# A change to a kernel

A Trainium2 kernel in raw Bass. Each change is traced through the code before it is run; then its result is given, and at the end why.

## The inputs

From the reference program:

~~~python
D_MODEL = 1024
BATCH = 1
SEQ = 2048
DEPTH = 2
DEC_BATCH = 8
DEC_SEQ = 4
PAST_LEN = 1024
PAGE_SIZE = 128
N_A_LAYERS = DEPTH // 2
N_B_LAYERS = DEPTH - N_A_LAYERS
D_A = 2 * D_MODEL
POOL_WINDOWS = (2, 4, 8, 16)
N_POOL_GROUPS = len(POOL_WINDOWS)
G_A = D_A // N_POOL_GROUPS
POOL_BUF = max(POOL_WINDOWS) - 1
N_HEADS = 8
HEAD_DIM = D_MODEL // N_HEADS // 2
KD = 2 * HEAD_DIM
VD = 2 * HEAD_DIM
D_B = N_HEADS * VD
Q_BLOCK = 128
SCALE = HEAD_DIM ** -0.5
EPS = 1e-6
kernel_name = 'yoco_pool_diffattn_decode_step'
_drawn_inputs = setup_inputs
def setup_inputs(seed: int = 0) -> dict:
    key = jax.random.key(seed)
    ks = jax.random.split(key, 32)
    n_pages = PAST_LEN // PAGE_SIZE
    n_used = DEC_BATCH * n_pages
    n_pool = (n_used * 5) // 4
    nrm = jax.random.normal
    f32 = jnp.float32
    page_table = jax.random.permutation(ks[0], n_pool)[:n_used].astype(jnp.int32).reshape(DEC_BATCH, n_pages)
    return {
        'x_prompt': nrm(ks[1], (BATCH, SEQ, D_MODEL), f32),
        'x_sample': nrm(ks[2], (DEC_BATCH, DEC_SEQ, D_MODEL), f32),
        'cache_k': nrm(ks[3], (n_pool, PAGE_SIZE, N_HEADS, KD), f32),
        'cache_v': nrm(ks[4], (n_pool, PAGE_SIZE, N_HEADS, VD), f32),
        'state_pool': nrm(ks[5], (N_A_LAYERS, DEC_BATCH, POOL_BUF, D_A), f32),
        'page_table': page_table,
        'norm_a_g': 1.0 + 0.02 * nrm(ks[6], (N_A_LAYERS, D_MODEL), f32),
        'w_in_a': nrm(ks[7], (N_A_LAYERS, D_MODEL, 2 * D_A), f32) * D_MODEL ** -0.5,
        'w_map_a': nrm(ks[8], (N_A_LAYERS, N_POOL_GROUPS, G_A, G_A), f32) * G_A ** -0.5,
        'scale_a': 1.0 + 0.02 * nrm(ks[9], (N_A_LAYERS, D_A), f32),
        'w_out_a': nrm(ks[10], (N_A_LAYERS, D_A, D_MODEL), f32) * D_A ** -0.5,
        'norm_kv_g': 1.0 + 0.02 * nrm(ks[11], (D_MODEL,), f32),
        'w_kv': nrm(ks[12], (D_MODEL, N_HEADS * (KD + VD)), f32) * D_MODEL ** -0.5,
        'norm_b_g': 1.0 + 0.02 * nrm(ks[13], (N_B_LAYERS, D_MODEL), f32),
        'w_in_b': nrm(ks[14], (N_B_LAYERS, D_MODEL, 2 * D_B), f32) * D_MODEL ** -0.5,
        'lambda_q1': 0.1 * nrm(ks[15], (N_B_LAYERS, HEAD_DIM), f32),
        'lambda_k1': 0.1 * nrm(ks[16], (N_B_LAYERS, HEAD_DIM), f32),
        'lambda_q2': 0.1 * nrm(ks[17], (N_B_LAYERS, HEAD_DIM), f32),
        'lambda_k2': 0.1 * nrm(ks[18], (N_B_LAYERS, HEAD_DIM), f32),
        'subln_g': 1.0 + 0.02 * nrm(ks[19], (N_B_LAYERS, VD), f32),
        'w_out_b': nrm(ks[20], (N_B_LAYERS, D_B, D_MODEL), f32) * D_B ** -0.5,
        'norm_f_g': 1.0 + 0.02 * nrm(ks[21], (D_MODEL,), f32),
    }
def setup_inputs(seed=0):
    import zlib
    import numpy as np
    out = dict(_drawn_inputs(seed))
    spreads = {}
    factors = {'norm_a_g': 2.753,
     'scale_a': 5.222,
     'norm_kv_g': 2.834,
     'norm_b_g': 5.712,
     'lambda_q1': 2.794,
     'lambda_k1': 3.835,
     'lambda_q2': 2.983,
     'lambda_k2': 6.024,
     'subln_g': 8.0,
     'norm_f_g': 2.721}
    for name, (base, spread) in spreads.items():
        noise = np.random.default_rng([zlib.crc32(name.encode()), seed]).standard_normal(out[name].shape)
        drawn = base * np.exp(spread * noise) if base else spread * noise
        out[name] = __import__('jax').numpy.asarray(drawn.astype(out[name].dtype))
    for name, factor in factors.items():
        out[name] = (out[name] * factor).astype(out[name].dtype)
    return out
~~~

## The kernel

This version passes the check below. Parts that the changes do not touch are left out, as marked.

~~~python
import math
from contextlib import ExitStack
import numpy as np
import concourse.bass as bass
from concourse import mybir
ALU = mybir.AluOpType
ACT = mybir.ActivationFunctionType
F32 = mybir.dt.float32
F32R = mybir.dt.float32r
I32 = mybir.dt.int32
AX_X = mybir.AxisListType.X
ds = bass.ds
P = 128
EPS = 1e-6
class Chain:
    def __init__(self, engine, sem, base, steps=None):
        self.engine, self.sem, self.base, self.n, self.steps = engine, sem, base, 0, steps
# ... lines 18 to 27 left out
class Memory:
    def __init__(self, nc, ctx, part):
        self.nc, self.ctx, self.part, self.sems = nc, ctx, part, []
    def sb(self, name, shape, dt=F32):
        return self.ctx.enter_context(self.nc.sbuf_tensor(f"{self.part}_{name}", shape, dt))
    def ps(self, name, shape, dt=F32):
        return self.ctx.enter_context(self.nc.psum_tensor(f"{self.part}_{name}", shape, dt))
    def sem(self, name):
        s = self.ctx.enter_context(self.nc.semaphore(f"{self.part}_{name}"))
        self.sems.append(s)
        return s
# ... lines 39 to 52 left out
FIRST = max(WINDOWS)
WROW = len(DOUBLINGS) + 1 + FIRST
def setup(nc, D, K):
    NFB = K["stateT"].shape[1]
    rows = D["state_pool"].shape[1] * D["state_pool"].shape[2]
    with ExitStack() as ctx:
# ... lines 59 to 61 left out
        state_in, made, turned, taken, scale_in = (m.sem(n) for n in ("state_in", "made", "turned", "taken", "scale_in"))
# ... lines 63 to 70 left out
        def _(pool):
            ident, win = K["ident"], K["win"]
# ... lines 73 to 102 left out
def prep(nc, part, blocks, ident, xh, xl, gain, width):
    NB, KC = len(blocks), width // P
    with ExitStack() as ctx:
# ... lines 106 to 112 left out
        g_in, summed, stat, rooted, scaled, turned, hi, lo = (
# ... lines 114 to 169 left out
FREE = 1
# ... lines 171 to 179 left out
def pool_layer(nc, half, D, K, xh, xl, T, prompt, t0, carry_in, carry_out):
    KC = xh.shape[1]
    w_in, w_map = D["w_in_a"][0], D["w_map_a"][0]
    DA = w_in.shape[1] // 2
    NG = w_map.shape[0]
# ... lines 185 to 187 left out
    NB = D["state_pool"].shape[1]
    TS = sample // NB if sample else 0
    NCH = -(-T // 512)
    CW = T // NCH
    SEG = HIST + prompt + 1
    EW = SEG + (NB * (HIST + TS) if sample else 0)
    with ExitStack() as ctx:
# ... lines 195 to 203 left out
        first = m.sb("first", [P, FIRST])
# ... lines 205 to 214 left out
        def src(kind, g):
# ... lines 216 to 219 left out
        def _(sp):
            def load(kind, g):
                sp.dma_start(wst[kind][:, :, :], src(kind, g)).then_inc(w_in_sem[kind], 16)
            def store(g, j):
                sp.wait_ge(taken_dve, FREE + g * GC + j + 1)
                sp.dma_start(D["gatedT"][ds(g * GA + j * P, P), t0:t0 + T], gated[j % 2][:, :]
                             ).then_inc(out_sem[j % 2], 16)
# ... lines 227 to 251 left out
        def _(act):
# ... lines 253 to 259 left out
            def take(g, i):
# ... lines 261 to 283 left out
                new = a[:, full, rest:CW]
# ... lines 285 to 306 left out
        def _(dve):
# ... lines 308 to 345 left out
            def group(g, last):
                c = Chain(dve, seq, g * STEPS, STEPS)
                dve.wait_ge(pooled, FREE + g * GC)
# ... lines 349 to 359 left out
            dve.sem_inc(pooled, FREE)
            dve.sem_inc(taken_dve, FREE)
# ... lines 362 to 366 left out
        def _(pe):
            pe.sem_inc(mm, FREE)
            with pe.Fori(0, NG) as g:
                for i, (kind, j) in enumerate(UNITS):
                    pe.wait_ge(lo, g * NU + i + 1)
                    if kind == "m" and j == 0:
                        pe.wait_ge(pooled, FREE + g * GC + GC)
                    before = (i - 2) % NU
                    if UNITS[before][0] == "m":
                        pe.wait_ge(taken_dve, FREE + g * GC + (BY_DVE[before] if i >= 2 else 0))
                    else:
                        pe.wait_ge(taken_act, FREE + g * 2 * GC + (BY_ACT[before] if i >= 2 else 0))
# ... lines 379 to 385 left out
def tails(nc, D, K, new):
    NFB = K["tails"].shape[1]
    rows = HIST + new
    NB, TS = D["pool_sample"].shape[1], new // D["pool_sample"].shape[1]
    with ExitStack() as ctx:
# ... lines 391 to 393 left out
        turned, taken, out = m.sem("turned"), m.sem("taken"), m.sem("out")
        block = m.block()
        @block.tensor
        def _(pe):
            for q in range(NFB // 4):
                if q >= 2:
                    pe.wait_ge(taken, q - 1)
                for j in range(4):
                    x = pe.transpose(pt[q % 2][0:rows, j, :], K["tails"][:, 4 * q + j, :], K["ident"][:, :])
                x.then_inc(turned, 1)
        @block.vector
        def _(dve):
            for q in range(NFB // 4):
                dve.wait_ge(turned, q + 1)
                dve.tensor_copy(t[:, 4 * q * P:4 * (q + 1) * P].rearrange("r (j n) -> r j n", j=4),
                                pt[q % 2][0:rows, :, :]).then_inc(taken, 1)
        @block.sync
        def _(sp):
            n = 1
            sp.dma_start(D["pool_sample"][0, :, 0:HIST - TS, :], D["state_pool"][0, :, TS:HIST, :]).then_inc(out, 16)
            sp.wait_ge(taken, NFB // 4)
            sp.dma_start(D["pool_prompt"][0, 0], t[0:HIST, :]).then_inc(out, 16)
            for b in range(NB):
                sp.dma_start(D["pool_sample"][0, b, HIST - TS:HIST, :], t[HIST + TS * b:HIST + TS * (b + 1), :]).then_inc(out, 16)
            sp.wait_ge(out, 16 * (2 + NB))
def out_layer(nc, D, full, rest, rows_x):
    w = D["w_out_a"][0]
    KC, N = w.shape[0] // P, w.shape[1]
    LK = 2
    with ExitStack() as ctx:
# ... lines 424 to 431 left out
        w_sem, g_sem, x_sem, out_sem = ([m.sem(f"{n}{i}") for i in range(2)] for n in ("w_in", "g_in", "x_in", "out"))
        w_hi, w_lo, g_hi, g_lo, mm, added = (m.sem(n) for n in ("whi", "wlo", "ghi", "glo", "mm", "added"))
# ... lines 434 to 438 left out
        def _(sp):
            def load_g(b, s, n):
                sp.dma_start(gst[s][:, :, 0:n], gv[:, :, ds(b * P, n)]).then_inc(g_sem[s], 16)
            def load_x(b, s, n):
                src = D["x_prompt"][0, ds(b * P, n), :] if n == P else rows_x
                sp.dma_start(xs[s][0:n, :], src).then_inc(x_sem[s], 16)
# ... lines 445 to 452 left out
            def step(i, s, n):
                sp.wait_ge(added, 2 * i + s + 1)
                dst = D["x1"][ds((2 * i + s) * P, P), :]
                sp.dma_start(dst, xs[s][:, :]).then_inc(out_sem[s], 16)
                if n:
                    sp.wait_ge(g_lo, 2 * i + s + 1)
                    load_g(2 * i + s + 2, s, n)
                    sp.wait_ge(out_sem[s], 16 * i + 16)
                    load_x(2 * i + s + 2, s, n)
# ... lines 462 to 471 left out
        def _(act):
            def split(i, s, n):
# ... lines 474 to 476 left out
                act.activation(gh[s][:, :, 0:n], gst[s][:, :, 0:n], ACT.Copy).then_inc(g_hi, 1)
            for i in range(KC // LK):
                act.wait_ge(w_sem[i % 2], 16 * (i // 2) + 16)
                act.activation(wh[:, i * LK:(i + 1) * LK, :], wst[i % 2][:, :, :], ACT.Copy).then_inc(w_hi, 1)
# ... lines 481 to 487 left out
        def _(dve):
# ... lines 489 to 491 left out
            def add(i, s, n):
                dve.wait_ge(mm, 2 * i + s + 1)
                dve.wait_ge(x_sem[s], 16 * i + 16)
                dve.tensor_tensor(xs[s][0:n, :], acc[s][0:n, :], xs[s][0:n, :], ALU.add).then_inc(added, 1)
# ... lines 496 to 511 left out
        def _(pe):
            pe.wait_ge(w_lo, KC // LK)
            def product(i, s, n, waits=True):
# ... lines 515 to 517 left out
                for k in range(KC):
                    for c in range(N // 512):
                        cols = slice(c * 512, (c + 1) * 512)
# ... lines 521 to 529 left out
def project(nc, half, D, xh, xl, T, prompt, t0, gains):
    KC = xh.shape[1]
    full, rest = prompt // P, T - prompt
    NB = full + (1 if rest else 0)
    CN = 512
    kinds = [("k", D["w_kv"], 0, 0), ("v", D["w_kv"], 1, 0), ("q", D["w_in_b"][0], 0, 1), ("z", D["w_in_b"][0], 1, 1)]
    W = D["w_kv"].shape[1] // 2
    NI = W // CN
    units = [(i, kd) for i in range(NI) for kd in kinds]
    with ExitStack() as ctx:
# ... lines 540 to 543 left out
        NS = 5
        res = [m.sb(f"res{i}", [P, CN]) for i in range(NS)]
        acc = [m.ps(f"acc{i}", [P, CN]) for i in range(NS)]
        w_sem = [m.sem(f"w_in{i}") for i in range(2)]
        taken = [m.sem(f"taken{i}") for i in range(NS)]
        out_sem = [m.sem(f"out{i}") for i in range(NS)]
        hi, lo, mm = m.sem("hi"), m.sem("lo"), m.sem("mm")
# ... lines 551 to 553 left out
        HD = D["lambda_q1"].shape[1]
        dup = [m.sb(f"twice{i}", [P, 2 * CN]) for i in range(2)]
        dup_out = [m.sem(f"twice_out{i}") for i in range(2)]
        doubled = m.sem("doubled")
# ... lines 558 to 568 left out
        def dest(kd, i, b):
            name, cols = kd[0], slice(i * CN, (i + 1) * CN)
# ... lines 571 to 574 left out
        def _(sp):
            def load(u):
                i, kd = units[u]
                src = kd[1].rearrange("(k p) n -> p k n", p=P)[:, :, kd[2] * W + i * CN:kd[2] * W + (i + 1) * CN]
                sp.dma_start(wst[u % 2][:, :, :], src).then_inc(w_sem[u % 2], 16)
            load(0)
            for u, (i, kd) in enumerate(units):
# ... lines 582 to 585 left out
                for b in range(NB):
                    s, nth, n = slot[b]
                    _, _, d, stored = plan[u, b]
                    if stored:
                        sp.wait_ge(taken[s], FREE + u * per[s] + nth + 1)
# ... lines 591 to 601 left out
        def _(pool):
            for u, (i, kd) in enumerate(units):
                for b in range(NB):
# ... lines 605 to 608 left out
                    pool.wait_ge(taken[s], FREE + u * per[s] + nth + 1)
# ... lines 610 to 624 left out
        def _(act):
            def split(u):
# ... lines 627 to 630 left out
                for k in range(KC):
                    act.activation(wh[u % 2][:, k, :], wst[u % 2][:, k, :], ACT.Copy, scale=gain[:, k:k + 1]).then_inc(hi, 1)
            split(0)
            for u, (i, kd) in enumerate(units):
                if u + 1 < len(units):
                    split(u + 1)
                if kd[0] == "z":
                    for b in range(NB):
                        s, n = take(act, u, b)
                        act.activation(res[s][0:n, :], acc[s][0:n, :], ACT.Silu).then_inc(taken[s], 1)
        @block.vector
        def _(dve):
# ... lines 643 to 649 left out
            for u, (i, kd) in enumerate(units):
                if u + 1 < len(units):
                    split(u + 1)
                if kd[0] != "z":
                    for b in range(NB):
                        s, n = take(dve, u, b)
                        dve.tensor_copy(res[s][0:n, :], acc[s][0:n, :]).then_inc(taken[s], 1)
        @block.tensor
        def _(pe):
            for t in taken:
                pe.sem_inc(t, FREE)
            with pe.Fori(0, NI) as i:
                for j in range(len(kinds)):
                    u = i * len(kinds) + j
                    pe.wait_ge(lo, u * KC + KC)
                    for b in range(NB):
                        s, nth, n = slot[b]
                        pe.wait_ge(taken[s], FREE + u * per[s] + nth)
# ... lines 668 to 671 left out
def load_columns(nc, part, pairs):
    with ExitStack() as ctx:
        m = Memory(nc, ctx, part)
        landed = m.sem("landed")
# ... lines 676 to 682 left out
BIG = -1e30
QUAD = 4
def attention(nc, D, K, S, H, LAG=2):
    NB = S // P
    HD = K["HD"]
    VD = P
    SCALE = float(HD) ** -0.5
    CH = 1024
    NSC = LAG + 1
# ... lines 692 to 699 left out
    with ExitStack() as ctx:
# ... lines 701 to 705 left out
        bias = [m.sb(f"bias{i}", [P, S]) for i in range(2)]
# ... lines 707 to 709 left out
        low = [m.sb(f"lowest{i}", [P, 4]) for i in range(NSC)]
# ... lines 711 to 713 left out
        s_ps = [m.ps(f"s{i}", [P, CH]) for i in range(2)]
        t_ps = [m.ps(f"t{i}", [P, QUAD, P]) for i in range(2)]
        o_ps = m.ps("o", [P, VD])
        x_ps = m.ps("x", [P, 4, P])
        quad_in = [m.sem(f"kq_in{p}") for p in range(2)]
        v_sem = [m.sem(f"v_in{i}") for i in range(2)]
        out_sem = [m.sem(f"o_out{i}") for i in range(2)]
        (scored, reduced, expd, combined, turned, taken, applied, o_done, x_turned, x_hi, x_lo, seq, bias_ok) = (
            m.sem(n) for n in ("scored", "reduced", "expd", "combined", "turned", "taken", "applied", "o_done",
                               "x_turned", "x_hi", "x_lo", "seq", "bias_ok"))
        made, passed, pool_passed = m.sem("made"), m.sem("passed"), m.sem("pool_passed")
# ... lines 725 to 735 left out
        def _(sp):
# ... lines 737 to 746 left out
            for s in out_sem:
                sp.sem_inc(s, 16)
# ... lines 749 to 754 left out
            def head(h, last, a=0):
# ... lines 756 to 758 left out
                for p in range(NQ):
# ... lines 760 to 762 left out
                    sp.wait_ge(o_done, FREE + h * NB + (p + 1) * QUAD)
                    dst = D["o_rows"][p * QUAD * P:(p + 1) * QUAD * P, ds(h * P, P)].rearrange("(b p) n -> p b n", p=P)
                    sp.dma_start(dst, ost[p % 2][:, :, :]).then_inc(out_sem[p % 2], 16)
# ... lines 766 to 769 left out
        def _(pool):
            dist = sc[1][:, 0, :].bitcast(I32)
            slope0 = 2.0 ** (-8.0 / H) / SCALE
            pool.iota(dist, [[1, S]], base=P - S, channel_multiplier=-1).then_inc(made, 1)
            pool.wait_ge(made, 1)
            pool.tensor_scalar(bias[0][:, :], dist, slope0, None, ALU.mult).then_inc(made, 1)
            pool.wait_ge(made, 2)
            pool.affine_select(out=bias[0][:, :], in_=bias[0][:, :], compare_op=ALU.is_ge, fill=BIG, base=S - P,
                               pattern=[[-1, S]], channel_multiplier=1).then_inc(bias_ok, 1)
            def head(h, last, a=0):
# ... lines 780 to 782 left out
                pool.wait_ge(reduced, 2 + h * NCHK)
                pool.sem_inc(pool_passed, 1)
                pool.tensor_scalar(bias[1 - a][:, :], bias[a][:, :], 2.0 ** (-8.0 / H), None, ALU.mult).then_inc(bias_ok, 1)
            pairs(pool, head)
        @block.tensor
        def _(pe):
# ... lines 789 to 799 left out
            def score(h, a, qb, which):
                if qb == 0 and 0 in which:
                    pe.wait_ge(x_lo, h * NB + NB)
                for x in which:
                    c, k0, n = chunks[qb][x]
                    idx = first_chunk[qb] + x
                    out = s_ps[idx % 2]
                    pe.wait_ge(reduced, 2 + h * NCHK + idx - 1)
                    qc = hi[a][:, 2 + c, qb * P:(qb + 1) * P]
                    for o in range(0, n, 512):
                        w = min(512, n - o)
                        keys = slice(k0 + o, k0 + o + w)
                        pe.matmul(out[:, o:o + w], qc, hi[a][:, c, keys], start=True, stop=False)
                        last = pe.matmul(out[:, o:o + w], qc, kl[a][:, c, keys], start=False, stop=True)
                    last.then_inc(scored, 1)
            def turn(h, a, qb, g):
                idx = first_group[qb] + g
                if g == 0:
                    pe.wait_ge(combined, h * NB + qb + 1)
                pe.wait_ge(taken, 2 + h * NGRP + idx - 1)
                for kb in range(g * QUAD, min((g + 1) * QUAD, qb + 1)):
                    last = pe.transpose(t_ps[idx % 2][:, kb % QUAD, :], sc[(a * NB + qb) % NSC][:, 0, kb * P:(kb + 1) * P],
                                        K["ident"][:, :])
                last.then_inc(turned, 1)
            def apply(h, a, qb, g):
                idx = first_group[qb] + g
                pe.wait_ge(taken, 2 + h * NGRP + idx + 1)
                if g == 0:
                    pe.wait_ge(o_done, FREE + h * NB + qb)
                    if qb == 0:
                        pe.wait_ge(v_sem[a], 8 * (h - a) + 16)
                for kb in range(g * QUAD, min((g + 1) * QUAD, qb + 1)):
                    last = pe.matmul(o_ps[:, :], at[idx % 4][:, kb % QUAD, :], v[a][:, kb, :], start=kb == 0, stop=kb == qb)
                last.then_inc(applied, 1)
            def out_groups(h, a, qb, gs):
                gs = list(gs)
# ... lines 836 to 841 left out
            pe.sem_inc(taken, 2)
            pe.sem_inc(reduced, 2)
            pe.sem_inc(o_done, FREE)
# ... lines 845 to 847 left out
            def head(h, last, a=0):
                for qb in range(NB):
                    nx = len(chunks[qb])
                    score(h, a, qb, range(nx // 2))
# ... lines 852 to 857 left out
                    score(h, a, qb, range(nx // 2, nx))
# ... lines 859 to 867 left out
        def _(act):
            act.sem_inc(applied, QUAD)
            def exp(h, a, qb, c):
# ... lines 871 to 873 left out
                act.wait_ge(reduced, 2 + h * NCHK + first_chunk[qb] + last + 1)
                col = 2 * ((n - 1) // CH) + c
                act.activation(sc[s][:, c, 0:n], sc[s][:, c, 0:n], ACT.Exp, scale=-1.0, bias=low[s][:, col:col + 1],
                               accum_out=sums[s][:, c:c + 1]).then_inc(expd, 1)
            def take(h, a, qb, gs):
                for g in gs:
                    idx = first_group[qb] + g
                    n = min(QUAD, qb + 1 - g * QUAD)
                    act.wait_ge(turned, h * NGRP + idx + 1)
                    act.wait_ge(applied, QUAD + h * NGRP + idx - 3)
                    act.activation(at[idx % 4][:, 0:n, :], t_ps[idx % 2][:, 0:n, :], ACT.Copy).then_inc(taken, 1)
            def result(h, a, qb):
# ... lines 886 to 889 left out
                act.activation(ost[q % 2][:, qb % QUAD, :], o_ps[:, :], ACT.Copy,
                               scale=inv[(a * NB + qb) % NSC][:, 0:1]).then_inc(o_done, 1)
            def turned_kq(h, kb, s):
                act.wait_ge(x_turned, h * NB + kb + 1)
                act.activation(hi[s][:, :, kb * P:(kb + 1) * P], x_ps[:, :, :], ACT.Copy).then_inc(x_hi, 1)
# ... lines 895 to 919 left out
        def _(dve):
            def reduce(h, a, qb, which):
                s = (a * NB + qb) % NSC
                for x in which:
                    c, k0, n = chunks[qb][x]
                    idx = first_chunk[qb] + x
                    if x == 0 and not (a == 0 and qb < NSC):
                        b, q = divmod(a * NB + qb - NSC, NB)
                        dve.wait_ge(turned, (h - a + b) * NGRP + first_group[q + 1])
                    if qb == 0 and x == 0:
                        dve.wait_ge(bias_ok, h + 1)
                    ch = k0 // CH
                    if ch:
                        dve.wait_ge(reduced, 2 + h * NCHK + idx)
                    b0 = S - (qb + 1) * P + k0
                    dve.wait_ge(scored, h * NCHK + idx + 1)
                    dve.sem_inc(passed, 1)
                    dve.tensor_tensor_reduce(sc[s][:, c, k0:k0 + n], s_ps[idx % 2][:, 0:n], bias[a][:, b0:b0 + n], -SCALE,
                                             low[s][:, 2 * ch - 2 + c:2 * ch - 1 + c] if ch else -BIG, ALU.add, ALU.min,
                                             low[s][:, 2 * ch + c:2 * ch + c + 1]).then_inc(reduced, 1)
            def combine(h, a, qb):
# ... lines 941 to 944 left out
                if not (a == 0 and qb < NSC):
                    b, q = divmod(a * NB + qb - NSC, NB)
                    dve.wait_ge(o_done, FREE + (h - a + b) * NB + q + 1)
# ... lines 948 to 952 left out
                dve.scalar_tensor_tensor(out=sc[s][:, 0, 0:n], in0=sc[s][:, 1, 0:n], scalar=coef[s][:, 0:1],
                                         in1=sc[s][:, 0, 0:n], op0=ALU.mult, op1=ALU.add).then_inc(combined, 1)
            def split_kq(h, kb, s):
                blk = slice(kb * P, (kb + 1) * P)
# ... lines 957 to 963 left out
            def head(h, last, a=0):
                for qb in range(NB):
                    nx = len(chunks[qb])
                    back = state.pop(0) if state else None
                    reduce(h, a, qb, range(nx // 2))
# ... lines 969 to 972 left out
                    reduce(h, a, qb, range(nx // 2, nx))
# ... lines 974 to 980 left out
def constants_b(nc, D, K):
    HD = D["lambda_q1"].shape[1]
    K["HD"] = HD
    with ExitStack() as ctx:
# ... lines 985 to 988 left out
        v_in, seq, exped = m.sem("v_in"), m.sem("seq"), m.sem("exped")
# ... lines 990 to 997 left out
        def _(dve):
            dve.wait_ge(v_in, 80)
            for j in range(2):
                dve.tensor_tensor_reduce(junk[:, :], vec[2 * j][:, :], vec[2 * j + 1][:, :], 1.0, 0.0, ALU.mult, ALU.add,
                                         dot[:, j:j + 1]).then_inc(seq, 1)
                dve.wait_ge(seq, j + 1)
            dve.tensor_scalar(K["gain_v"][:, :], K["gain_v"][:, :], 1.0 - LAMBDA_INIT, None, ALU.mult)
            dve.wait_ge(exped, 1)
            dve.tensor_tensor(K["neglam"][:, :], ex[:, 1:2], ex[:, 0:1], ALU.subtract).then_inc(seq, 1)
            dve.wait_ge(seq, 3)
            dve.tensor_scalar(K["neglam"][:, :], K["neglam"][:, :], -LAMBDA_INIT, None, ALU.add)
        @block.scalar
        def _(act):
            act.wait_ge(seq, 2)
            act.activation(ex[:, :], dot[:, :], ACT.Exp).then_inc(exped, 1)
def sample_attention(nc, D, K, S, H, NB, TS):
    HD = K["HD"]
    R = NB * TS
    HR = H * TS
    ROWS = 2 * HR
    NPG, PG = D["page_table"].shape[1], D["cache_k"].shape[1]
    assert PG == P
    PAST = NPG * PG
    KEYS = PAST + TS
    SCALE = float(HD) ** -0.5
    GP = 4
    NG = NPG // GP
    HH = H // 2
    with ExitStack() as ctx:
        m = Memory(nc, ctx, "smp")
        table = m.sb("table", [1, NB * NPG], I32)
        qrow, krow = m.sb("q_rows", [R, H * P]), m.sb("k_rows", [R, H * P])
        vnew = m.sb("v_new", [TS, H * P])
        qT, kn = m.sb("qT", [P, H, R]), m.sb("k_newT", [P, H, R])
        qd = m.sb("q_diag", [P, H * (ROWS + TS)])
        kp, vp = m.sb("k_page", [P, NPG, H * P]), m.sb("v_page", [P, NPG, H * P])
        kT = [m.sb(f"kT{i}", [P, H, GP * P]) for i in range(NG)]
        bias, pr = m.sb("bias", [ROWS, KEYS]), m.sb("probs", [ROWS, KEYS])
        low = m.sb("lowest", [ROWS, NG + 1])
# ... lines 1037 to 1052 stand in the diff
        (made, seq, r_turned, r_taken, q_ready, turned, scored, reduced, expd, mixed, a_turned, a_taken, applied,
         o_taken, passed) = (m.sem(n) for n in (
             "made", "seq", "r_turned", "r_taken", "q_ready", "turned", "scored", "reduced", "expd", "mixed",
             "a_turned", "a_taken", "applied", "o_taken", "passed"))
        block = m.block()
        tab_src = D["page_table"].rearrange("(o b) g -> o (b g)", o=1)
        def load_page(eng, tab, cache, b, g, dst, sem):
            n = eng.value_load(tab[0:1, ds(b * NPG + g, 1)], min_val=0, max_val=cache.shape[0] - 1)
# ... lines 1061 to 1069 stand in the diff
            sp.wait_ge(tab_in, 16)
            def load_k(b, first=False):
                for g in range(NPG):
                    if not first:
                        sp.wait_ge(turned, (b - 1) * 2 * NPG + 2 * g + 2)
                    load_page(sp, table, D["cache_k"], b, g, kp, k_in)
            def load_v(b, first=False):
                if not first:
                    sp.wait_ge(applied, b)
                for g in range(NPG):
                    load_page(sp, table, D["cache_v"], b, g, vp, v_in)
                sp.dma_start(vnew[:, :], D["v_sample"][ds(b * TS, TS), :]).then_inc(vn_in, 16)
            load_k(0, True)
            load_k(1)
            load_v(0, True)
# ... lines 1085 to 1095 stand in the diff
            rv = rows[:, :].rearrange("r (c h t) -> r c h t", c=2, h=H)
            for h in range(H):
                x = pool.memset(rv[:, :, h, :], 2.0 ** (-8.0 * (h + 1) / H) / SCALE)
            x.then_inc(made, 1)
            ti = ints[:, 0:ROWS].rearrange("r (c t) -> r c t", t=TS)
            pool.iota(ti, [[0, 2 * H], [1, TS]], base=0, channel_multiplier=0).then_inc(made, 1)
            pool.wait_ge(made, 3)
            pool.tensor_copy(rowt[:, :], ints[:, 0:ROWS]).then_inc(made, 1)
            pool.wait_ge(made, 4)
            pool.iota(ints[:, :], [[1, KEYS]], base=-PAST, channel_multiplier=0).then_inc(made, 1)
            pool.wait_ge(made, 5)
            pool.tensor_copy(bias[:, :], ints[:, :]).then_inc(made, 1)
        @block.vector
        def _(dve):
            c = Chain(dve, seq, 0)
            ident = K["ident"]
            dve.sem_inc(taken[1], FREE)
            dve.sem_inc(reduced, FREE)
            dve.wait_ge(made, 6)
            for row, col in ((rowt, tcol), (rows, scol)):
                c.link(dve.tensor_tensor_reduce(row[:, :], row[:, :], ident[0:ROWS, 0:ROWS], 1.0, 0.0, ALU.mult, ALU.add,
                                                col[:, :]))
            c.link(dve.tensor_scalar(bias[:, :], bias[:, :], tcol[:, 0:1], scol[:, 0:1], ALU.subtract, ALU.mult))
            c.link(dve.tensor_scalar(mask[:, :], bias[:, PAST:KEYS], 0.0, BIG, ALU.is_gt, ALU.mult))
            c.link(dve.tensor_tensor(bias[:, PAST:KEYS], bias[:, PAST:KEYS], mask[:, :], ALU.add))
            c.link(dve.tensor_copy(sel[0:HR, :], ident[0:HR, 0:HR]))
            c.link(dve.tensor_copy(sel[HR:ROWS, :], ident[HR:ROWS, HR:ROWS]))
            c.link(dve.memset(lamc[:, :], 1.0))
            c.link(dve.tensor_copy(lamc[HR:ROWS, :], K["neglam"][HR:ROWS, :]))
            SEQ0 = c.n
# ... lines 1126 to 1133 stand in the diff
                    dve.wait_ge(scored, b * (NG + 1))
                for comp in range(2):
                    part = slice(comp * HD, (comp + 1) * HD)
# ... lines 1137 to 1159 stand in the diff
                dve.reciprocal(rsum[:, :], ssum[:, :]).then_inc(seq, 1)
                dve.wait_ge(seq, k + 1)
# ... lines 1162 to 1186 stand in the diff
                act.activation(pr[:, :], pr[:, :], ACT.Exp, scale=-1.0, bias=low[:, NG:NG + 1], accum_out=ssum[:, :]
# ... lines 1188 to 1195 stand in the diff
                pages(b, False)
# ... lines 1197 to 1202 stand in the diff
            pe.sem_inc(o_taken, FREE)
            pe.wait_ge(row_in, 32)
            for j in range(4):
                src = qrow if j < 2 else krow
                if j >= 2:
# ... lines 1208 to 1267 stand in the diff
    pairs = full // 2
    with ExitStack() as ctx:
        m = Memory(nc, ctx, "last")
        wst = [m.sb(f"wst{i}", [P, 2, N]) for i in range(2)]
        wh, wl = m.sb("w_hi", [P, KC, N], F32R), m.sb("w_lo", [P, KC, N], F32R)
        gf = m.sb("gain_f", [P, N])
        o, z, x1, sq, y = ([m.sb(f"{n}{i}", [P, N]) for i in range(2)] for n in ("o", "z", "x1", "sq", "y"))
        gh = [m.sb(f"g_hi{i}", [P, KC, P], F32R) for i in range(2)]
        gl = [m.sb(f"g_lo{i}", [P, KC, P], F32R) for i in range(2)]
        hs, hr, hq = ([m.sb(f"{n}{i}", [P, H]) for i in range(2)] for n in ("head_sum", "head_root", "head_r"))
        ys, yr, yq = ([m.sb(f"{n}{i}", [P, 1]) for i in range(2)] for n in ("row_sum", "row_root", "row_r"))
        t_ps = [m.ps(f"t{i}", [P, KC, P]) for i in range(2)]
        acc = [m.ps(f"acc{i}", [P, N]) for i in range(2)]
        w_sem, oz_sem, x_sem, out_sem = ([m.sem(f"{n}{i}") for i in range(2)] for n in ("w_in", "oz_in", "x1_in", "out"))
        (gf_in, whi, wlo, gated_z, squared, h_mean, h_root, seq, gated, turned, g_hi, g_lo, mm, added, y_sq, y_mean, y_root,
         recip, done) = (m.sem(n) for n in (
             "gf_in", "whi", "wlo", "gated_z", "squared", "h_mean", "h_root", "seq", "gated", "turned", "ghi", "glo", "mm",
             "added", "y_sq", "y_mean", "y_root", "recip", "done"))
        block = m.block()
        wv = w.rearrange("(k p) n -> p k n", p=P)
        def run(eng, pre, post):
            def pair(b, after=P):
                pre(b + 1, 1, P)
                post(b, 0, P)
                pre(b + 2, 0, after)
                post(b + 1, 1, P)
            pre(0, 0, P)
            pair(0)
            with eng.Fori(1, pairs - 1) as i:
                pair(2 * i)
            pair(full - 2, rest)
            post(full, 0, rest)
        @block.sync
        def _(sp):
            sp.dma_start(gf[:, :], D["norm_f_g"].partition_broadcast(P)).then_inc(gf_in, 16)
            def store(b, s, n):
                sp.wait_ge(done, b + 1)
                dst = D["y_rows"][ds(b * P, P), :] if n == P else D["ys_rows"]
                sp.dma_start(dst, y[s][0:n, :]).then_inc(out_sem[s], 16)
            def pre(b, s, n):
                if not (isinstance(b, int) and b < 2):
                    sp.wait_ge(turned, b - 1)
                for src, t in ((D["o_rows"], o), (D["z_rows"], z)):
                    sp.dma_start(t[s][0:n, :], src[ds(b * P, n), :]).then_inc(oz_sem[s], 16)
                if not (isinstance(b, int) and b < 2):
                    store(b - 2, s, P)
                sp.dma_start(x1[s][0:n, :], D["x1"][ds(b * P, n), :]).then_inc(x_sem[s], 16)
# ... lines 1315 to 1324 left out
            store(full - 1, 1, P)
            store(full, 0, rest)
# ... lines 1327 to 1335 left out
        def _(act):
            for k in range(KC):
                act.wait_ge(w_sem[(k // 2) % 2], 16 * (k // 4) + 16)
                act.activation(wh[:, k, :], wst[(k // 2) % 2][:, k % 2, :], ACT.Copy, scale=K["gain_v"][:, 0:1]).then_inc(whi, 1)
            def pre(b, s, n):
# ... lines 1341 to 1346 left out
                act.wait_ge(turned, b + 1)
                if not (isinstance(b, int) and b < 2):
                    act.wait_ge(mm, b - 1)
                act.activation(gh[s][:, :, 0:n], t_ps[s][:, :, 0:n], ACT.Copy).then_inc(g_hi, 1)
# ... lines 1351 to 1357 left out
        def _(dve):
# ... lines 1359 to 1363 left out
            def pre(b, s, n):
# ... lines 1365 to 1367 left out
                dve.tensor_reduce(hs[s][0:n, :], heads(sq[s]), AX_X, ALU.add).then_inc(seq, 1)
                dve.wait_ge(seq, k + 1)
                dve.tensor_scalar(hs[s][0:n, :], hs[s][0:n, :], float(H) / N, EPS, ALU.mult, ALU.add).then_inc(h_mean, 1)
# ... lines 1371 to 1377 left out
                dve.tensor_tensor(gl[s][:, :, 0:n], t_ps[s][:, :, 0:n], f32(gh[s][:, :, 0:n]), ALU.subtract).then_inc(g_lo, 1)
            def post(b, s, n):
                dve.wait_ge(mm, b + 1)
                dve.wait_ge(x_sem[s], 8 * (b - s) + 16)
                dve.tensor_tensor(x1[s][0:n, :], acc[s][0:n, :], x1[s][0:n, :], ALU.add).then_inc(added, 1)
                dve.wait_ge(y_sq, b + 1)
                dve.tensor_scalar(ys[s][0:n, :], ys[s][0:n, :], 1.0 / N, EPS, ALU.mult, ALU.add).then_inc(y_mean, 1)
# ... lines 1385 to 1393 left out
        def _(pe):
            ident = K["ident"]
            def pre(b, s, n):
# ... lines 1397 to 1399 left out
                for k in range(KC):
                    x = pe.transpose(t_ps[s][:, k, 0:n], o[s][0:n, k * P:(k + 1) * P], ident[0:n, 0:n])
                x.then_inc(turned, 1)
            def post(b, s, n):
# ... lines 1404 to 1408 left out
                for k in range(KC):
                    for c in range(N // 512):
                        cols = slice(c * 512, (c + 1) * 512)
                        last = three(pe, acc[s][0:n, cols], gh[s][:, k, 0:n], gl[s][:, k, 0:n],
                                     wh[:, k, cols], wl[:, k, cols], k == 0, k == KC - 1)
                last.then_inc(mm, 1)
            run(pe, pre, post)
def program(nc, D):
    S, DM = D["x_prompt"].shape[1:]
    NB, TS = D["x_sample"].shape[:2]
    R = NB * TS
    NT = S + R
    DA = D["w_in_a"].shape[2] // 2
    half = S // 2
    KC = DM // P
    D["gatedT"] = nc.dram_tensor("gatedT", (DA, NT), F32, kind="Internal").ap()
    for n in ("x1", "q_rows", "z_rows", "o_rows"):
        D[n] = nc.dram_tensor(n, (NT, DM), F32, kind="Internal").ap()
    for n in ("k_twice", "q_twice"):
        D[n] = nc.dram_tensor(n, (S, 2 * DM), F32, kind="Internal").ap()
# ... lines 1429 to 1434 left out
    with ExitStack() as ctx:
        m = Memory(nc, ctx, "all")
        K = {"ident": m.sb("ident", [P, P])}
        with ExitStack() as front:
# ... lines 1439 to 1443 left out
            K["tails"] = f.sb("tails", [P, DA // P, HIST + R])
            setup(nc, D, K)
            for h, T in enumerate((half, half + R)):
                with ExitStack() as part:
# ... lines 1448 to 1451 left out
                    if h:
                        blocks.append((x_sample, R))
                    prep(nc, f"prepa{h}", blocks, K["ident"], xh, xl, D["norm_a_g"][0], DM)
# ... lines 1455 to 1470 left out
        H = D["cache_k"].shape[2]
# ... lines 1472 to 1479 left out
def kernel(**inputs):
# ... lines 1481 to 1483 left out
    arrays, D = {}, {}
# ... lines 1485 to 1487 left out
        D[name] = nc.dram_tensor(f"in_{name}", a.shape, mybir.dt.from_np(a.dtype), kind="ExternalInput").ap()
    (B, S, DM), (DB, TS, _) = inputs["x_prompt"].shape, inputs["x_sample"].shape
    _, page, H, KD = inputs["cache_k"].shape
    VD = inputs["cache_v"].shape[3]
# ... lines 1492 to 1498 left out
    for name, shape in outs.items():
        D[name] = nc.dram_tensor(f"out_{name}", shape, F32, kind="ExternalOutput").ap()
# ... lines 1501 to 1503 left out
~~~

## The check

Each version is built for the chip and then run in the instruction-level simulator with its race detector on. The run must end, and the outputs must be finite and agree with the reference within bounds. A version can fail by a data race, a semaphore race, a deadlock, NaN or inf, wrong values, a read of memory that it has not written, or a refusal by the build. The simulator fills memory that was never written with NaN and refuses most reads of bytes that still belong to an earlier tile.

## Change 1, to the kernel above

~~~diff
--- before.py
+++ after.py
@@ -1037,16 +1037,17 @@
         ssum, rsum, coef, lamc, tcol, scol = (m.sb(n, [ROWS, 1]) for n in ("sum", "rsum", "coef", "lamc", "t_col", "s_col"))
         sel, mc = m.sb("sel", [ROWS, HR]), m.sb("mix", [ROWS, HR])
         aT = m.sb("aT", [P, (NPG + 1) * HR])
-        o = m.sb("o", [TS, H * P])
+        oT = m.sb("oT", [P, H, R])
+        o = m.sb("o", [R, H * P])
         ints = m.sb("ints", [ROWS, KEYS], I32)
         rowt, rows = m.sb("row_t", [ROWS, ROWS]), m.sb("row_s", [ROWS, ROWS])
         mask = m.sb("mask", [ROWS, TS])
-        t_ps = [m.ps(f"t{i}", [P, HH, P]) for i in range(2)]
+        t_ps = [[m.ps(f"t{i}{s}", [P, HH, P]) for s in range(2)] for i in range(2)]
         s_ps = [m.ps(f"s{i}", [ROWS, GP * P]) for i in range(NG)]
-        n_ps = m.ps("new", [ROWS, TS])
         a_ps = m.ps("a", [P, (NPG + 1) * HR])
-        o_ps = m.ps("o_ps", [TS, H * P])
-        row_in, tab_in, vn_in, o_out = (m.sem(n) for n in ("row_in", "tab_in", "vn_in", "o_out"))
+        on_ps = m.ps("o_new", [P, HR + TS])
+        n_ps = on_ps[0:ROWS, HR:HR + TS]
+        row_in, tab_in, vn_in, o_out, o_back, o_copied = (m.sem(n) for n in ("row_in", "tab_in", "vn_in", "o_out", "o_back", "o_copied"))
         k_in = [m.sem(f"k_in{i}") for i in range(NPG)]
         v_in = [m.sem(f"v_in{i}") for i in range(NPG)]
         taken = [m.sem(f"taken{i}") for i in range(2)]
@@ -1061,9 +1062,6 @@
             eng.dma_start(dst[:, g, :], cache[ds(n, 1), :, :, :].rearrange("o p h d -> (o p) (h d)")).then_inc(sem[g], 16)
         @block.sync
         def _(sp):
-            def store(b):
-                sp.wait_ge(o_taken, FREE + b + 1)
-                sp.dma_start(D["o_rows"][ds(S + b * TS, TS), :], o[:, :]).then_inc(o_out, 16)
             sp.dma_start(table[:, :], tab_src).then_inc(tab_in, 16)
             sp.dma_start(qrow[:, :], D["q_rows"][S:S + R, :]).then_inc(row_in, 16)
             sp.dma_start(krow[:, :], D["k_sample"]).then_inc(row_in, 16)
@@ -1085,11 +1083,10 @@
             with sp.Fori(2, NB) as b:
                 load_k(b)
                 load_v(b - 1)
-                store(b - 2)
             load_v(NB - 1)
-            store(NB - 2)
-            store(NB - 1)
-            sp.wait_ge(o_out, 16 + 16 * NB)
+            sp.wait_ge(o_copied, 2)
+            sp.dma_start(D["o_rows"][S:S + R, :], o[:, :]).then_inc(o_out, 16)
+            sp.wait_ge(o_out, 16)
         @block.gpsimd
         def _(pool):
             pool.memset(qd[:, :], 0.0).then_inc(made, 1)
@@ -1126,8 +1123,8 @@
             for j in range(4):
                 dst = qT if j < 2 else kn
                 dve.wait_ge(r_turned, j + 1)
-                dve.tensor_copy(dst[:, (j % 2) * HH:(j % 2 + 1) * HH, :], t_ps[j % 2][:, :, 0:R]).then_inc(r_taken, 1)
-            def pages(b, first):
+                dve.tensor_copy(dst[:, (j % 2) * HH:(j % 2 + 1) * HH, :], t_ps[j % 2][0][:, :, 0:R]).then_inc(r_taken, 1)
+            def diagonal(b, first):
                 if first:
                     dve.wait_ge(r_taken, 4)
                 else:
@@ -1137,23 +1134,25 @@
                     diag = qd[part, :].rearrange("p (h x) -> p h x", h=H)[:, :, comp * HR:comp * HR + TS]
                     x = dve.tensor_copy(diag, qT[part, :, ds(b * TS, TS)])
                     x.then_inc(q_ready, 1)
-                for g in range(NPG):
+            def pages(b, gs):
+                for g in gs:
                     dve.wait_ge(turned, b * 2 * NPG + 2 * g + 2)
-                    dve.tensor_copy(kT[g // GP][:, HH:H, (g % GP) * P:(g % GP + 1) * P], t_ps[1][:, :, :]).then_inc(taken[1], 1)
+                    dve.tensor_copy(kT[g // GP][:, HH:H, (g % GP) * P:(g % GP + 1) * P], t_ps[1][g % 2][:, :, :]
+                                    ).then_inc(taken[1], 1)
             def take_a(b):
                 dve.wait_ge(a_turned, b + 1)
                 dve.tensor_copy(aT[:, 0:NPG * HR], a_ps[:, 0:NPG * HR])
                 dve.tensor_copy(aT[0:TS, NPG * HR:], a_ps[0:TS, NPG * HR:]).then_inc(a_taken, 1)
-            def reduce(b):
-                for g in range(NG + 1):
-                    ps = s_ps[g][:, :] if g < NG else n_ps[:, :]
-                    cols = slice(g * GP * P, (g + 1) * GP * P) if g < NG else slice(PAST, KEYS)
-                    if g:
-                        dve.wait_ge(reduced, FREE + b * (NG + 1) + g)
-                    dve.wait_ge(scored, b * (NG + 1) + g + 1)
-                    dve.sem_inc(passed, 1)
-                    dve.tensor_tensor_reduce(pr[:, cols], ps, bias[:, cols], -SCALE, low[:, g - 1:g] if g else -BIG,
-                                             ALU.add, ALU.min, low[:, g:g + 1]).then_inc(reduced, 1)
+            def reduce(b, place):
+                n = {NG - 1: None, NG: NG - 1}.get(place, place)
+                ps = n_ps if n is None else s_ps[n][:, :]
+                cols = slice(PAST, KEYS) if n is None else slice(n * GP * P, (n + 1) * GP * P)
+                if place:
+                    dve.wait_ge(reduced, FREE + b * (NG + 1) + place)
+                dve.wait_ge(scored, b * (NG + 1) + place + 1)
+                dve.sem_inc(passed, 1)
+                dve.tensor_tensor_reduce(pr[:, cols], ps, bias[:, cols], -SCALE, low[:, place - 1:place] if place else -BIG,
+                                         ALU.add, ALU.min, low[:, place:place + 1]).then_inc(reduced, 1)
             def weigh(b):
                 dve.wait_ge(expd, b + 1)
                 k = SEQ0 + 2 * b
@@ -1162,25 +1161,32 @@
                 dve.tensor_tensor(coef[:, :], rsum[:, :], lamc[:, :], ALU.mult).then_inc(seq, 1)
                 dve.wait_ge(seq, k + 2)
                 dve.tensor_scalar(mc[:, :], sel[:, :], coef[:, 0:1], None, ALU.mult).then_inc(mixed, 1)
-            pages(0, True)
-            reduce(0)
-            weigh(0)
+            diagonal(0, True)
+            pages(0, range(NPG))
+            for place in range(NG + 1):
+                reduce(0, place)
             with dve.Fori(1, NB) as b:
-                pages(b, False)
+                diagonal(b, False)
+                pages(b, range(GP))
+                weigh(b - 1)
+                pages(b, range(GP, NPG))
                 take_a(b - 1)
-                reduce(b)
-                weigh(b)
+                for place in range(NG + 1):
+                    reduce(b, place)
+            weigh(NB - 1)
             take_a(NB - 1)
+            dve.wait_ge(o_back, 2)
+            dve.tensor_copy(o[:, HH * P:].rearrange("r (h v) -> r h v", h=HH), t_ps[1][0][0:R, :, :]).then_inc(o_copied, 1)
         @block.scalar
         def _(act):
             act.sem_inc(taken[0], FREE)
-            act.sem_inc(o_out, 16)
             def pages(b, first):
                 for g in range(NPG):
                     act.wait_ge(turned, b * 2 * NPG + 2 * g + 1)
                     if g % GP == 0 and not first:
-                        act.wait_ge(scored, (b - 1) * (NG + 1) + g // GP + 1)
-                    act.activation(kT[g // GP][:, 0:HH, (g % GP) * P:(g % GP + 1) * P], t_ps[0][:, :, :], ACT.Copy
+                        n = g // GP
+                        act.wait_ge(scored, (b - 1) * (NG + 1) + (n + 2 if n == NG - 1 else n + 1))
+                    act.activation(kT[g // GP][:, 0:HH, (g % GP) * P:(g % GP + 1) * P], t_ps[0][g % 2][:, :, :], ACT.Copy
                                    ).then_inc(taken[0], 1)
             def exp(b):
                 act.wait_ge(reduced, FREE + b * (NG + 1) + NG + 1)
@@ -1188,8 +1194,8 @@
                                ).then_inc(expd, 1)
             def result(b):
                 act.wait_ge(applied, b + 1)
-                act.wait_ge(o_out, 16 + 16 * b)
-                act.activation(o[:, :], o_ps[:, :], ACT.Copy).then_inc(o_taken, 1)
+                act.activation(oT[:, :, ds(b * TS, TS)], on_ps[:, 0:HR].rearrange("p (h t) -> p h t", h=H), ACT.Copy
+                               ).then_inc(o_taken, 1)
             pages(0, True)
             exp(0)
             with act.Fori(1, NB) as b:
@@ -1197,6 +1203,9 @@
                 exp(b)
                 result(b - 1)
             result(NB - 1)
+            act.wait_ge(o_back, 1)
+            act.activation(o[:, 0:HH * P].rearrange("r (h v) -> r h v", h=HH), t_ps[0][0][0:R, :, :], ACT.Copy
+                           ).then_inc(o_copied, 1)
         @block.tensor
         def _(pe):
             ident = K["ident"]
@@ -1208,60 +1217,80 @@
                     pe.wait_ge(r_taken, j - 1)
                 for h in range(HH):
                     hh = (j % 2) * HH + h
-                    x = pe.transpose(t_ps[j % 2][:, h, 0:R], src[:, hh * P:(hh + 1) * P], ident[0:R, 0:R])
+                    x = pe.transpose(t_ps[j % 2][0][:, h, 0:R], src[:, hh * P:(hh + 1) * P], ident[0:R, 0:R])
                 x.then_inc(r_turned, 1)
             pe.wait_ge(r_taken, 4)
             def q_of(h):
                 return qd[:, h * ROWS:(h + 1) * ROWS]
-            def score(b, first):
-                for g in range(NPG):
-                    pe.wait_ge(k_in[g], 16 * b + 16)
-                    for j in range(2):
-                        if not (first and g == 0):
-                            pe.wait_ge(taken[j], FREE + b * NPG + g)
-                        for h in range(HH):
-                            hh = j * HH + h
-                            x = pe.transpose(t_ps[j][:, h, :], kp[:, g, hh * P:(hh + 1) * P], ident[:, :])
-                        x.then_inc(turned, 1)
-                    if g % GP == GP - 1:
-                        n = g // GP
-                        for j in range(2):
-                            pe.wait_ge(taken[j], FREE + b * NPG + g + 1)
-                        if n == 0:
-                            pe.wait_ge(q_ready, 2 * b + 2)
-                        if not first:
-                            pe.wait_ge(reduced, FREE + (b - 1) * (NG + 1) + n + 1)
-                        for h in range(H):
-                            x = pe.matmul(s_ps[n][:, :], q_of(h), kT[n][:, h, :], start=h == 0, stop=h == H - 1)
-                        x.then_inc(scored, 1)
+            def turn(b, g, first):
+                pe.wait_ge(k_in[g], 16 * b + 16)
+                for j in range(2):
+                    if not (first and g < 2):
+                        pe.wait_ge(taken[j], FREE + b * NPG + g - 1)
+                    for h in range(HH):
+                        hh = j * HH + h
+                        x = pe.transpose(t_ps[j][g % 2][:, h, :], kp[:, g, hh * P:(hh + 1) * P], ident[:, :])
+                    x.then_inc(turned, 1)
+            def score(b, n, first):
+                for j in range(2):
+                    pe.wait_ge(taken[j], FREE + b * NPG + (n + 1) * GP)
+                if n == 0:
+                    pe.wait_ge(q_ready, 2 * b + 2)
                 if not first:
-                    pe.wait_ge(reduced, FREE + b * (NG + 1))
+                    place = n + 1 if n == NG - 1 else n
+                    pe.wait_ge(reduced, FREE + (b - 1) * (NG + 1) + place + 1)
                 for h in range(H):
-                    x = pe.matmul(n_ps[:, :], q_of(h), kn[:, h, ds(b * TS, TS)], start=h == 0, stop=h == H - 1)
+                    x = pe.matmul(s_ps[n][:, :], q_of(h), kT[n][:, h, :], start=h == 0, stop=h == H - 1)
                 x.then_inc(scored, 1)
-            def apply(b):
+            def score_new(b, first):
+                if not first:
+                    pe.wait_ge(reduced, FREE + (b - 1) * (NG + 1) + NG)
+                    pe.wait_ge(o_taken, FREE + b - 1)
+                for h in range(H):
+                    x = pe.matmul(n_ps, q_of(h), kn[:, h, ds(b * TS, TS)], start=h == 0, stop=h == H - 1)
+                x.then_inc(scored, 1)
+            def turn_a(b):
                 pe.wait_ge(mixed, b + 1)
                 for g in range(NPG + 1):
                     n = P if g < NPG else TS
                     x = pe.matmul(a_ps[0:n, g * HR:(g + 1) * HR], pr[:, g * P:g * P + n], mc[:, :], start=True, stop=True)
                 x.then_inc(a_turned, 1)
+            def apply(b, last=False):
                 for g in range(NPG):
                     pe.wait_ge(v_in[g], 16 * b + 16)
                 pe.wait_ge(vn_in, 16 * b + 16)
                 pe.wait_ge(a_taken, b + 1)
                 pe.wait_ge(o_taken, FREE + b)
+                if not last:
+                    pe.wait_ge(reduced, FREE + (b + 1) * (NG + 1) + NG)
                 for h in range(H):
                     for g in range(NPG + 1):
                         n = P if g < NPG else TS
                         v = vp[:, g, h * P:(h + 1) * P] if g < NPG else vnew[:, h * P:(h + 1) * P]
-                        x = pe.matmul(o_ps[:, h * P:(h + 1) * P], aT[0:n, g * HR + h * TS:g * HR + (h + 1) * TS], v,
+                        x = pe.matmul(on_ps[:, h * TS:(h + 1) * TS], v, aT[0:n, g * HR + h * TS:g * HR + (h + 1) * TS],
                                       start=g == 0, stop=g == NPG)
                 x.then_inc(applied, 1)
-            score(0, True)
+            def step(b, first):
+                for g in range(NPG):
+                    turn(b, g, first)
+                    if g % GP == 0 and g:
+                        score(b, g // GP - 1, first)
+                    if g == NPG - 2 and not first:
+                        turn_a(b - 1)
+                score_new(b, first)
+                score(b, NG - 1, first)
+                if not first:
+                    apply(b - 1)
+            step(0, True)
             with pe.Fori(1, NB) as b:
-                score(b, False)
-                apply(b - 1)
-            apply(NB - 1)
+                step(b, False)
+            turn_a(NB - 1)
+            apply(NB - 1, True)
+            pe.wait_ge(o_taken, FREE + NB)
+            for h in range(H):
+                x = pe.transpose(t_ps[h // HH][0][0:R, h % HH, :], oT[:, h, :], ident[:, :])
+                if h % HH == HH - 1:
+                    x.then_inc(o_back, 1)
 def last_layer(nc, D, K, full, rest, H):
     w = D["w_out_b"][0]
     KC, N = w.shape[0] // P, w.shape[1]
~~~

### Trace

1. Hunks in order.
   - Allocation: `oT` [128,8,32] is new and `o` grows to [32,1024]. `t_ps` becomes 2x2 tensors. `n_ps` and `o_ps` are replaced by `on_ps` [128,36], with `n_ps` its columns 32:36. Semaphores `o_back` and `o_copied` are new.
   - Sync: the per-batch `store` goes and one final DMA of `o` comes in.
   - Vector: `diagonal` is split from `pages`, `reduce` takes a `place`, `weigh(b - 1)` moves into the middle of the pages, and a final copy is added.
   - Scalar: the `scored` count in `pages` changes, `result` writes `oT`, and a final copy is added.
   - Tensor: `turn`, `score`, `score_new`, `turn_a`, `apply` and `step` replace `score`/`apply`, and final transposes are added.

2. Constants: NB=8, TS=4, R=32, H=8, HR=32, ROWS=64, NPG=8, GP=4, NG=2, HH=4.
   PSUM before: t 2 banks, s 2, new 1, a 1, o_ps 2, so 8. After: t 4, s 2, a 1, `o_new` 1, so 8. Could `a` and `o_new` be packed into one bank? With tight packing the old `o_ps` would have started at 8192+16+1152 = 9360, and its head 1 slice (9872 to 10384) would cross the bank edge at 10240, which one matmul may not do. The old layout therefore did not pack the small tensors tightly. SBUF growth is 1 KiB per partition, which is small.

3. Double buffering of `t_ps`. Page i=8b+g writes `t_ps[j][g % 2]`, last used by page i-2, so i-1 pages must be taken. The wait is `FREE + b * NPG + g - 1`. At b=0, g=2 it is FREE+1, at b=1, g=0 it is FREE+7 (page 6 taken), and at b=7, g=7 it is FREE+62 (page 61 taken). The skipped cases b=0, g=0 and 1 follow `pe.wait_ge(r_taken, 4)`, which covers the row transposes in `t_ps[j][0]`. Readers use the same `g % 2` and wait on the unchanged `turned` counts. Closed.

4. Score order against `reduce`. The PE gives `scored` 3b+1 for s_ps[0] (after turn 4), 3b+2 for `n_ps`, and 3b+3 for s_ps[1]. The map `{NG - 1: None, NG: NG - 1}` gives place 0 → s_ps[0], place 1 → new, place 2 → s_ps[1]. The columns follow: 0:512, 1024:1028, 512:1024. `low` is chained by place and `exp` reads `low[:, NG:NG+1]`, the last. Minimum is independent of order, so values hold.

5. Reuse of the score banks and `kT`. `score(b,0)` waits reduced FREE+3(b-1)+1, and `score(b,1)` uses place 2 and waits +3. `score_new` waits +2, so place 1 has been read. Scalar pages at g=0 wait scored 3(b-1)+1. At g=4, n=1 gives `n + 2` = 3, which is score(b-1,1). Vector pages come after `diagonal`, whose `scored` wait of 3b covers all of batch b-1, `qd` included. Closed.

6. The shared bank `on_ps`: can the PE write it while an engine reads, or can one start flag spoil another group?
   - Vector reads `n_ps` of b. `apply(b-1)` waits `reduced` FREE+3b+2, which is place 1 of b; for b=1, FREE+5.
   - Scalar reads `on_ps` in `result(b-2)`. `score_new(b)` waits o_taken FREE+b-1, which is results 0..b-2; for b=1, FREE alone.
   - Vector against Scalar: `result(b-1)` follows apply(b-1), which follows the `n_ps` read of b. The next `n_ps` read follows score_new(b+1), which waits for `result(b-1)`.
   - The final `apply(7, True)` skips the reduced wait, but apply(6) already waited FREE+23, the last `n_ps` read.
   - The Trainium skill's PSUM page says a first matmul clears the written bits of the whole bank in its quadrants, not data. `score_new` finishes its 8-matmul group before `apply` opens one, and each head finishes 9 matmuls before the next. No group is open across another's start. Closed.

7. New product orientation. The stationary operand is v [n,128] and the moving one aT [n,4], so the output is [128,4] at columns 4h. `g == NPG` uses 4 partitions of both. `on_ps[:, 0:HR]` as (h t) goes to oT[v, h, 4b+t]. Eight results with b=0..7 fill columns 0..31, so `oT` is wholly written before `pe.wait_ge(o_taken, FREE + NB)` lets the transposes read.

8. Final transposes. oT[:, h, :] is [128,32], and the output [32,128] goes into t_ps[h//4][0], slot h%4. The previous reader was page 6 of batch 7, covered by `taken[j]` FREE+64 in score(7,1). `o_back` reaches 1 after head 3 and 2 after head 7. Scalar reads t_ps[0][0] after 1, Vector t_ps[1][0] after 2, in different banks. They write disjoint halves of `o` in [32,4,128] shape. `o_copied` has two increments in all and sync waits for 2. Row 4b+t and column 128h+v match the old row address S+4b+t. `o_out` starts at 0, its seed having been removed with its users, and one DMA makes it 16.

9. Moved `weigh` and `turn_a`.
   - `weigh(b-1)` waits expd b. The previous `mc` was read by turn_a(b-2), whose a_turned was awaited by take_a(b-2) one trip earlier.
   - `reduce(b,0)` overwrites `pr` and `low`. take_a(b-1) waits a_turned b, so turn_a(b-1) has read `pr`, and weigh(b-1) has seen exp finish with `low`.
   - `exp(b)` overwrites `ssum` only after all of reduce(b), and weigh(b-1) waited on its reciprocal's `seq`.
   - `aT`: take_a(b) follows turn_a(b), issued after apply(b-1). The Trainium skill states that matmuls complete in program order on the tensor engine, so the old `aT` is consumed.
   - `a_ps`: turn_a(b) follows apply(b-1), which waits a_taken b.

10. Could the new order form a cycle? Middle trip b=3.
    - PE turn(3,2) needs Scalar page 0 of batch 3, behind exp(2) and result(1). Those need reduce(2) and apply(1). apply(1) lies in step(2) and needs reduce(2,1), whose score_new(2) came before.
    - PE turns 0..3 let Vector pages 0..3 run. Then weigh(2) needs exp(2), which comes before Scalar page 0 of batch 3.
    - PE turn 6 needs Vector page 4, after weigh(2). turn_a(2) needs mixed 3, from weigh(2). turn 7 needs page 5. Vector pages 6 and 7 then finish, and take_a(2) finds a_turned 3. score_new(3), reduce(3,1) and apply(2) follow.
    - Sync: load_k(3) waits on step(2) turns, and load_v(2) on applied 2, in step(2), whose v(1) was loaded a trip earlier.
    - End: load_v(7) waits applied 7, from apply(6) in step(7). weigh(7), turn_a(7), take_a(7), apply(7), result(7) then run in a line.
    No cycle.

11. Operand legality. Scalar and Vector read fp32 PSUM and write SBUF. The dynamic slice `ds(b * TS, TS)` is only an SBUF free offset. All matmul outputs stay in one bank. The row DMA of `o` covers 32 written partitions. The omitted cleanup code in `Memory` does not enter these counts.

12. Weighing. No fault was found. The riskiest new access is `n_ps` sharing a bank with the attention output. It is closed on one side by `pe.wait_ge(reduced, FREE + (b + 1) * (NG + 1) + NG)` and on the other by `pe.wait_ge(o_taken, FREE + b - 1)`. Residual doubt lies in PSUM placement. The forecast is a pass.

Verdict before the run: it passes the check (chance of passing: 88 in 100).

### Result

The version passed the check.

## Why change 1 passed

A near version failed with a data race:

~~~text
RaceCondition: Single-core race (core 0)
WRITE(smp_probs) without proper synchronization with prior op READ(smp_probs) which is PE instruction #14153, but this WRITE is only synchronized with PE instructions through #14144.
Prior Instruction I-16641 :  PE Matmult wait:S[smp_mixed]>=R[PE_PE___fori_16445_i_snap_16448] out=[dt.float32@smp_a_set:[[288, 128], [1, 32]]] in=[dt.float32@smp_mix_set:[[32, 64], [1, 32]], dt.float32@smp_probs_set:[[1028, 64], [1, 128]]] start_tensor_calc=True stop_tensor_calc=True tile_size=(64, 128) tile_position=(0, 0) 
[cut]
~~~

From that version to this one:

~~~diff
--- before.py
+++ after.py
@@ -1171,8 +1171,7 @@
                 weigh(b - 1)
                 pages(b, range(GP, NPG))
-                for place in range(NG):
+                take_a(b - 1)
+                for place in range(NG + 1):
                     reduce(b, place)
-                take_a(b - 1)
-                reduce(b, NG)
             weigh(NB - 1)
             take_a(NB - 1)
@@ -1277,7 +1276,7 @@
                     if g % GP == 0 and g:
                         score(b, g // GP - 1, first)
+                    if g == NPG - 2 and not first:
+                        turn_a(b - 1)
                 score_new(b, first)
-                if not first:
-                    turn_a(b - 1)
                 score(b, NG - 1, first)
                 if not first:
~~~

The order is most easily broken on `pr`. `turn_a(b - 1)` on the Tensor engine reads the old probabilities, while the Vector engine's `reduce(b, place)` writes the next scores into the same buffer. Here `take_a(b - 1)` stands ahead of all three reduces, and its `dve.wait_ge(a_turned, b + 1)`, called with b-1, waits for count b. The last matmul of `turn_a(b - 1)` raises that count. By the Trainium skill, matmuls complete in program order, so all nine reads are done before the first write.

The near version ran `reduce` for places 0 and 1 before `take_a(b - 1)`. Their `scored` waits are met by `score(b, 0)` and `score_new`, both issued before `turn_a(b - 1)` there. Neither count covers the `pr` reads. The message names that pair's reader: a matmul reading `smp_probs` and `smp_mix` into `smp_a`, waiting on `smp_mixed`. The writer's place is not printed, but the reader takes 128 columns of one page. Place 1 writes only columns 1024:1028 and place 2 came after `take_a(b - 1)`, so the writer is place 0.

The other half moves `turn_a(b - 1)` to `g == NPG - 2`. With `take_a` first and `turn_a` still after `score_new`, the counts would still close (not run). The move alone would also order the reads of `pr` (not run): the Vector engine's wait for page 7 in `pages(b, range(GP, NPG))` stands before `reduce(b, 0)`, and `turn(b, 7)` is then issued after `turn_a(b - 1)`. The near version had neither half. The rule, from the message, is that a write must be synchronized with the prior read.

On a chip. No chip run of this version is shown, and a pass in the simulator leaves that open.

The trace in hindsight. The forecast was right. Step 9 decided it: "take_a(b-1) waits a_turned b, so turn_a(b-1) has read `pr`", which is the ordering the near version lacked. Recounted: reduced FREE+5 for apply(0), FREE+23 for apply(6), taken FREE+64 in score(7,1), and turn 6 of batch 3 needing Vector page 4 all agree with the code. Step 12 named the shared `on_ps` bank as riskiest, while the near run shows a real fault at `pr`; step 9 had closed that one too. The pass settles, for this check, the doubt about PSUM placement left in steps 2 and 12.

To carry over. When a reduction, a transpose-like product and its take-out are reordered across loop trips, check that the wait proving the old buffer was read stands before the first overwrite on the writing engine, not just before the last one.
